# A change to a kernel

A Trainium2 kernel in Tile for eight cores. Each change is traced through the code before it is run; then its result is given, and at the end why.

## The inputs

From the reference program:

~~~python
D_MODEL = 1024
BATCH = 1
SEQ = 512
DEPTH = 1
GRID_W = 64
HEAD_DIM = 64
N_Q_HEADS = 8
N_KV_HEADS = 2
Q_PER_KV = N_Q_HEADS // N_KV_HEADS
ATTN_WIDTH = N_Q_HEADS * HEAD_DIM
KV_WIDTH = N_KV_HEADS * HEAD_DIM
Q_BLOCK = 128
ROPE_THETA = 10000.0
AXIAL_DIM = HEAD_DIM // 2
SSD_D_INNER = D_MODEL
SSD_HEADDIM = 64
SSD_HEADS = SSD_D_INNER // SSD_HEADDIM
SSD_GROUPS = 2
SSD_HEADS_PER_GROUP = SSD_HEADS // SSD_GROUPS
SSD_STATE = 128
CONV_K = 5
CHUNK = 128
CONV_CH = SSD_D_INNER + 2 * SSD_GROUPS * SSD_STATE
N_BRANCH = 2
D_FF = ((8 * D_MODEL // 3 + 255) // 256) * 256
EPS = 1e-6
IN_SPLITS = (ATTN_WIDTH, KV_WIDTH, KV_WIDTH, SSD_D_INNER, CONV_CH, 2 * SSD_HEADS, N_BRANCH * D_MODEL)
D_IN_PROJ = sum(IN_SPLITS)
kernel_name = "hybrid_gqa_ssd_gated_sandwich_block"
_drawn_inputs = setup_float32
def setup_float32(seed: int = 0) -> dict:
    key = jax.random.key(0)
    ks = jax.random.split(key, 24)
    L = DEPTH
    nrm = lambda k, shape, fan_in: jax.random.normal(k, shape, jnp.float32) * fan_in ** -0.5
    gain = lambda k, shape: 1.0 + 0.05 * jax.random.normal(k, shape, jnp.float32)
    dt0 = jnp.exp(jax.random.uniform(ks[6], (2, L, SSD_HEADS), jnp.float32, math.log(1e-3), math.log(1e-1)))
    dt_bias = dt0 + jnp.log(-jnp.expm1(-dt0))
    a_log = jnp.log(jax.random.uniform(ks[7], (2, L, SSD_HEADS), jnp.float32, 1.0, 16.0))
    return {
        "x": jax.random.normal(ks[0], (BATCH, SEQ, D_MODEL), jnp.float32),
        "w_in": nrm(ks[1], (L, D_MODEL, D_IN_PROJ), D_MODEL),
        "q_norm": gain(ks[2], (L, HEAD_DIM)),
        "k_norm": gain(ks[3], (L, HEAD_DIM)),
        "conv_w": nrm(ks[4], (L, CONV_K, CONV_CH), CONV_K),
        "conv_b": 0.02 * jax.random.normal(ks[5], (L, CONV_CH), jnp.float32),
        "dt_bias_f": dt_bias[0],
        "dt_bias_b": dt_bias[1],
        "a_log_f": a_log[0],
        "a_log_b": a_log[1],
        "d_skip": 1.0 + 0.1 * jax.random.normal(ks[8], (L, SSD_HEADS), jnp.float32),
        "ssd_norm": gain(ks[9], (L, SSD_D_INNER)),
        "w_attn_proj": nrm(ks[10], (L, ATTN_WIDTH, D_MODEL), ATTN_WIDTH),
        "w_ssd_proj": nrm(ks[11], (L, SSD_D_INNER, D_MODEL), SSD_D_INNER),
        "w_out": nrm(ks[12], (L, D_MODEL, D_MODEL), D_MODEL),
        "norm1_pre": gain(ks[13], (L, D_MODEL)),
        "norm1_post": gain(ks[14], (L, D_MODEL)),
        "norm2_pre": gain(ks[15], (L, D_MODEL)),
        "norm2_post": gain(ks[16], (L, D_MODEL)),
        "w_gate_up": nrm(ks[17], (L, D_MODEL, 2 * D_FF), D_MODEL),
        "w_down": nrm(ks[18], (L, D_FF, D_MODEL), D_FF),
    }
def setup_float32(seed=0):
    import zlib
    import numpy as np
    out = dict(_drawn_inputs(seed))
    spreads = {}
    factors = {'q_norm': 8.0, 'k_norm': 8.0, 'conv_b': 2.845}
    for name, (base, spread) in spreads.items():
        noise = np.random.default_rng([zlib.crc32(name.encode()), seed]).standard_normal(out[name].shape)
        drawn = base * np.exp(spread * noise) if base else spread * noise
        out[name] = __import__('jax').numpy.asarray(drawn.astype(out[name].dtype))
    for name, factor in factors.items():
        out[name] = (out[name] * factor).astype(out[name].dtype)
    return out
def setup_inputs():
    return {k: jnp.asarray(v).astype(jnp.bfloat16) for k, v in setup_float32(0).items()}
~~~

## The kernel

This version passes the check below. Parts that the changes do not touch are left out, as marked.

~~~python
import numpy as np
import ml_dtypes
import concourse.bass as bass
from concourse import mybir
F32 = mybir.dt.float32
BF = mybir.dt.bfloat16
ALU = mybir.AluOpType
ACT = mybir.ActivationFunctionType
AX = mybir.AxisListType
GROUPS = [list(range(8))]
EPS = 1e-6
def input_shard_spec():
    return {}
def _consts():
    p = np.arange(128)
    mf = (p[:, None] <= p[None, :]).astype(float)
    mb = (p[:, None] >= p[None, :]).astype(float)
    sel = np.zeros((128, 4, 128))
    for h in range(4):
        sel[h * 3:h * 3 + 3, h, :] = 1.0
    inv = 10000.0 ** (-np.arange(0, 32, 2, dtype=np.float32) / 32)
    ang = np.zeros((128, 4, 2, 16), np.float32)
# ... lines 23 to 30 left out
def kernel(tc, ins, outs):
    nc = tc.nc
    pe, dve, act, pool, sp = nc.tensor, nc.vector, nc.scalar, nc.gpsimd, nc.sync
# ... lines 34 to 41 left out
    with (tc.sbuf_pool(name="sb", bufs=1) as sb, tc.psum_pool(name="ps", bufs=8) as ps,
          tc.manual_schedule(engines={mybir.EngineType.Activation, mybir.EngineType.PE,
                                      mybir.EngineType.DVE, mybir.EngineType.Pool})):
        def T(shape, dt, name, tag=None):
            return sb.tile(shape, dt, name=name, tag=tag or name)
        def P(shape=(128, 512), dt=F32, tag="bank"):
            return ps.tile(list(shape), dt, name=tag, tag=tag, bufs=6 if tag == "bank" else 2)
        def A():
            return P(tag="acc")
        rga = T([128, 8, 64], BF, "rga")
        rgs = T([128, 8, 64], BF, "rgs")
        ry = T([128, 8, 64], BF, "ry")
        ra = T([128, 8, 64], BF, "ra")
        hall = [T([128, 8, 2, 64], BF, f"hall{j}") for j in range(4)]
        rpart = [T([128, 8, 2, 64], BF, f"rpart{j}") for j in range(4)]
        rout = T([128, 8, 512], BF, "rout")
        shared = [rga, rgs, ry, ra] + hall + rpart + [rout]
        def tmp(name):
            return sb.tile([128, 512], F32, name=name, tag="tmp", bufs=4)
        zero = T([128, 512], BF, "zero")
        dve.memset(zero[:], 0.0)
        def warm(n):
            b = P()
            for _ in range(n):
                pe.matmul(b[:], lhsT=zero[:, 0:128], rhs=zero[:], start=True, stop=True)
        xs = [T([128, 1024], BF, f"x{t}", f"big{t}") for t in range(4)]
        for t in range(4):
            sp.dma_start(out=xs[t][:], in_=x[t * 128:(t + 1) * 128, :])
        cb = T([128, 1280], BF, "cb")
        cf = T([128, 256], F32, "cf")
        pool.dma_start(out=cb[:, 0:256], in_=cb_d[:, 0:256])
        pr = T([64, 128], BF, "pr")
        prn = T([32, 128], BF, "prn")
        dve.memset(pr[32:64, :], 0.0)
        sp.dma_start(out=pr[0:8, :], in_=ins["norm1_pre"][0].rearrange("(a b) -> a b", b=128))
        gqk = T([128, 2, 64], BF, "gqk")
        pool.dma_start(out=gqk[:, 0, :], in_=ins["q_norm"][0].partition_broadcast(128))
        pool.dma_start(out=gqk[:, 1, :], in_=ins["k_norm"][0].partition_broadcast(128))
# ... lines 80 to 89 left out
        for h in range(2):
            pool.dma_start(out=dsk[h * 64:(h + 1) * 64, :],
                           in_=ins["d_skip"][0, bass.ds(pid * 2 + h, 1)].partition_broadcast(64))
        def wcols(tile, dst, off, n, eng=sp):
            eng.dma_start(out=tile[:, :, dst:dst + n],
                          in_=w_in[:, bass.ds(off, n)].rearrange("(k p) c -> p k c", p=128))
# ... lines 96 to 100 left out
        wga = T([128, 8, 128], BF, "wga")
# ... lines 102 to 124 left out
        xo = T([64, 1024], BF, "xo")
# ... lines 126 to 128 left out
        sp.dma_start(out=wsp[:], in_=ins["w_ssd_proj"][0].rearrange("(k p) c -> p k c", p=128))
        sp.dma_start(out=xo[:], in_=x[bass.ds(pid * 64, 64), :])
        sp.dma_start(out=wo[:], in_=ins["w_out"][0].rearrange("(k p) c -> p k c", p=128))
        wgu = ins["w_gate_up"][0]
        sp.dma_start(out=wg[:], in_=wgu[:, bass.ds(pid * 352, 352)].rearrange("(k p) c -> p k c", p=128))
        sp.dma_start(out=wu[:], in_=wgu[:, bass.ds(2816 + pid * 352, 352)].rearrange("(k p) c -> p k c", p=128))
        wdn = ins["w_down"][0]
        sp.dma_start(out=wd[:, 0:2, :], in_=wdn[bass.ds(pid * 352, 256), :].rearrange("(k p) c -> p k c", p=128))
        sp.dma_start(out=wd[0:96, 2, :], in_=wdn[bass.ds(pid * 352 + 256, 96), :])
        ident, ones, triF, triB, bigF, bigB = (cb[:, i * 128:(i + 1) * 128] for i in range(6))
        sel = cb[0:12, 768:1280].rearrange("p (h m) -> p h m", h=4)
        cosv, sinv = (cf[:, 128 * i:128 + 128 * i].rearrange("p (b a i) -> p b a i", b=4, a=2)
                      for i in range(2))
        epst = T([128, 1], F32, "epst")
        dve.memset(epst[:], EPS)
        LNEXP, SILU, EXP = "natural_log_exp_and_others", "silu_and_others", "exp_and_others"
        def rsqrt(dst, src, scale, n):
            v = sb.tile([128, 64], F32, name="rsq", tag="rsq", bufs=4)
            act.activation(v[:, 0:n], src, ACT.Ln, scale=scale, bias=epst[:])
            act.activation(dst, v[:, 0:n], ACT.Exp, scale=-0.5)
# ... lines 149 to 163 left out
        sst = T([128, 4], F32, "sst")
        rst = T([128, 4], F32, "rst")
        drs = T([128, 4, 128], BF, "drs")
        warm(12)
        def squares(t):
            scr = tmp("scr")[:].bitcast(BF)
            act.activation(scr[:, 0:512], xs[t][:, 0:512], ACT.Square, accum_out=ssq[:, t, 0:1])
            dve.scalar_tensor_tensor(scr[:, 512:1024], xs[t][:, 512:1024], 1.0, xs[t][:, 512:1024],
                                     ALU.mult, ALU.mult, accum_out=ssq[:, t, 1:2])
        def scales(p):
            q = slice(2 * p, 2 * p + 2)
            dve.tensor_tensor(sst[:, q], ssq[:, q, 0], ssq[:, q, 1], ALU.add)
            rsqrt(rst[:, q], sst[:, q], 1.0 / 1024, 2)
        def diags(p):
            for t in (2 * p, 2 * p + 1):
                dve.tensor_scalar(drs[:, t, :], ident, rst[:, t:t + 1], None, ALU.mult)
        squares(0)
        squares(1)
        scales(0)
        squares(2)
        diags(0)
        g1 = T([128, 8], F32, "g1")
        tp = P((128, 8), BF)
        pe.transpose(tp[:], pr[0:8, :], ident[0:8, 0:8])
        dve.tensor_copy(g1[:], tp[:])
        squares(3)
        xT = T([128, 8, 512], BF, "xT")
        xb = [P() if k < 6 else A() for k in range(8)]
        def flip_x(p):
            for k in range(8):
                for t in (2 * p, 2 * p + 1):
                    pe.matmul(xb[k][:, t * 128:(t + 1) * 128], lhsT=xs[t][:, k * 128:(k + 1) * 128], rhs=drs[:, t, :],
                              start=True, stop=True)
        def evac_x(p, ks):
            n = slice(256 * p, 256 * p + 256)
            for k in ks:
                if k % 2 == 0:
                    dve.tensor_scalar(xT[:, k, n], xb[k][:, n], g1[:, k:k + 1], None, ALU.mult)
                else:
                    act.activation(xT[:, k, n], xb[k][:, n], ACT.Copy, scale=g1[:, k:k + 1])
        flip_x(0)
        evac_x(0, range(4))
        scales(1)
        evac_x(0, (5, 7))
        diags(1)
        flip_x(1)
        evac_x(0, (4, 6))
        evac_x(1, range(8))
        act.activation(ea[:], p4[:, 1, :], ACT.Exp)
        dskf = T([128, 1], F32, "dskf")
        pool.tensor_copy(dskf[:], dsk[:])
        prT = T([128, 64], F32, "prT")
        tp = P((128, 64), BF)
        pe.transpose(tp[:], pr[:], ident[0:64, 0:64])
        dve.tensor_copy(prT[:, 40:60], tp[:, 40:60])
        v1 = T([128, 4, 64], BF, "v1")
        dtr = T([128, 4, 4], F32, "dtr")
        stk = T([128, 4, 384], BF, "stk")
        qb = []
        for hb in range(2):
# ... lines 224 to 230 left out
        H = []
        for hb in range(2):
            v = qb[hb]
            bs = slice(2 * hb, 2 * hb + 2)
            sq = T([128, 2, 2, 64], F32, f"sq{hb}")
            qkv = v[:, :, 0:128].rearrange("p b (j d) -> p b j d", j=2)
            act.activation(sq[:], qkv, ACT.Square)
            act.activation(v1[:, bs, :], v[:, :, 128:192], ACT.Copy)
            t1 = T([128, 2, 2, 64], F32, f"qc{hb}")
            t2 = T([128, 2, 128], F32, f"qs{hb}")
            dve.tensor_tensor(t1[:], qkv, cosg[:, bs], ALU.mult)
# ... lines 242 to 244 left out
                dve.tensor_tensor(ov[:, :, :, h, :], rv[:, :, :, 1 - h, :], gv[:, :, :, h, :], ALU.mult)
            dve.tensor_tensor(dtr[:, bs, :], v[:, :, 192:196], p4[:, 0:1, :].broadcast_to([128, 2, 4]), ALU.add)
            H.append((bs, sq, t1, t2, ov))
        dt = T([128, 4, 4], F32, "dt")
        dta = T([128, 4, 4], F32, "dta")
        R_ = []
        for hb in range(2):
# ... lines 252 to 263 left out
        for hb in range(2):
# ... lines 265 to 273 left out
        for sv, qf in H:
            dve.tensor_tensor(sv[:, :, :, 1, :], qf[:], sv[:, :, :, 0, :], ALU.subtract)
        def proj(w):
            b = P()
            for k in range(8):
                pe.matmul(b[:], lhsT=w[:, k, :], rhs=xT[:, k, :], start=(k == 0), stop=(k == 7))
            return b
# ... lines 281 to 286 left out
        def convproj(j):
            b = proj((wx, wB, wC)[j])
            u = T([128, 516], BF, f"u{'xBC'[j]}")
            pool.memset(u[:, 0:2], 0.0)
            pool.memset(u[:, 514:516], 0.0)
            if j == 1:
                dve.tensor_copy(u[:, 2:514], b[:])
            else:
                act.activation(u[:, 2:514], b[:], ACT.Copy)
            us.append(u)
        def split3(src, nm):
            a3 = T([128, 4, 4, 3], BF, nm)
            r = [src] + [T([128, 4, 4], F32, f"{nm}r{i}") for i in range(2)]
            for i in range(3):
                dve.tensor_copy(a3[:, :, :, i], r[i][:])
                if i < 2:
                    dve.tensor_tensor(r[i + 1][:], r[i][:], a3[:, :, :, i], ALU.subtract)
            return a3
# ... lines 305 to 314 left out
        QQ = T([128, 512], BF, "QQ")
        KK = T([128, 512], BF, "KK")
        QL = T([64, 512], BF, "QL")
# ... lines 318 to 320 left out
        convproj(2)
        d3 = split3(adt, "d3")
        apos = T([128, 4, 4], F32, "apos")
        R = T([12, 512], BF, "R")
        abig = [T([128, 4, 128], F32, f"abig{c}", ["wx", "cosg", "sing", None][c]) for c in range(4)]
        def cumsums():
            cs = P()
            csv = cs[:, 0:48].rearrange("p (b h c) -> p b h c", b=4, h=4)
            for d, tri in ((0, triF), (1, triB)):
                h = slice(2 * d, 2 * d + 2)
                pe.matmul(csv[:, :, h, :], lhsT=tri, rhs=d3[:, :, h, :], start=True, stop=False)
                for j in range(1, 4) if d else range(3):
                    o_, n = (slice(0, j), j) if d else (slice(j + 1, 4), 3 - j)
                    pe.matmul(csv[:, o_, h, :], lhsT=ones, rhs=d3[:, j:j + 1, h, :].broadcast_to([128, n, 2, 3]),
                              start=False, stop=(j == 2 + d))
            dve.tensor_reduce(apos[:], csv, AX.X, ALU.add)
            for c in (2, 0, 3, 1):
                pool.tensor_tensor(abig[c][:], (bigB if c >= 2 else bigF).unsqueeze(1).broadcast_to([128, 4, 128]),
                                   apos[:, :, c].unsqueeze(2).broadcast_to([128, 4, 128]), ALU.subtract)
            return split3(apos, "a3")
        def rows(a3):
            rT = P((12, 512), BF)
            for b in range(4):
                pe.transpose(rT[:, b * 128:(b + 1) * 128], a3[:, b, :, :].rearrange("p h s -> p (h s)"), ident)
            dve.tensor_copy(R[:], rT[:])
# ... lines 346 to 348 left out
        ptT = [None] * 4
        def score(b):
            n = slice(b * 128, b * 128 + 128)
            s = P()
            pe.matmul(s[:], lhsT=QQ[:, n], rhs=KK[:], start=True, stop=False)
            pe.matmul(s[:], lhsT=QL[:, n], rhs=KK[0:64, :], start=False, stop=True)
            negm = T([128, 1], F32, f"negm{b}")
            dve.tensor_reduce(negm[:], s[:], AX.X, ALU.max, negate=True)
            pb = T([128, 512], BF, f"pb{b}")
            psum = T([128, 1], F32, f"psum{b}")
            act.activation(pb[:], s[:], ACT.Exp, bias=negm[:], accum_out=psum[:])
            pbs[b] = pb, psum
        def soft(b):
            pb, psum = pbs[b]
            dve.reciprocal(psum[:], psum[:])
            dve.tensor_scalar(pb[:], pb[:], psum[:], None, ALU.mult)
        def flip(b):
            pt_ = P((128, 512), BF)
            for c in range(4):
                pe.transpose(pt_[:, c * 128:(c + 1) * 128], pbs[b][0][:, c * 128:(c + 1) * 128], ident)
            pT = T([128, 512], BF, f"pT{b}")
            dve.tensor_copy(pT[:], pt_[:])
            ptT[b] = pT
        def pv(b):
            for c in range(4):
                pe.matmul(o[0:64, b * 128:b * 128 + 128], lhsT=v1[:, c, :], rhs=ptT[b][:, c * 128:(c + 1) * 128],
                          start=(c == 0), stop=(c == 3))
        def convmm(j):
            c = P()
            for tap in range(5):
                pe.matmul(c[:], lhsT=diag[:, j * 5 + tap, :], rhs=us[j][:, tap:tap + 512],
                          start=(tap == 0), stop=(tap == 4))
            cps[j] = c
        def convact(j):
            s = T([128, 512], BF, f"s{'xBC'[j]}")
            act.activation(s[:], cps[j][:], ACT.Silu, bias=prT[:, 57 + j:58 + j])
            conv[j] = s
        with tc.collective(replica_groups=GROUPS, shared_outs=[t[:] for t in shared], sems=14) as cc:
            A2A = "R P S F -> S P R F"
            score(0)
            score(1)
            convmm(1)
            a3 = cumsums()
            score(2)
            soft(0)
            score(3)
            soft(1)
            rows(a3)
            convmm(2)
            o = A()
            flip(0)
            act.preload_act_table_set(SILU)
# ... lines 401 to 410 left out
            pv(1)
            def decay(h):
                banks = []
                for d in (1, 0):
                    c = 2 * d + h
                    al = P()
                    pe.matmul(al[:], lhsT=sel[:, c, :], rhs=R[:], start=True, stop=True)
                    df = tmp("df")
                    dve.tensor_tensor(df[:], al[:], abig[c][:].rearrange("p b l -> p (b l)"), ALU.add)
                    banks.append((al, df))
                return banks
            CBs = []
            for b in range(4):
                s = P()
                pe.matmul(s[:], lhsT=conv[1][:, b * 128:(b + 1) * 128], rhs=conv[2][:], start=True, stop=True)
# ... lines 426 to 429 left out
                    dve.tensor_copy(t[:], s[:])
                CBs.append(t)
            flip(3)
            xcT = conv[0]
            xp = P((128, 512), BF)
            for b in range(4):
                pe.transpose(xp[:, b * 128:(b + 1) * 128], xcT[:, b * 128:(b + 1) * 128], ident)
            pv(2)
            banks0 = decay(0)
            xd = []
            for d in range(2):
                t = T([128, 4, 2, 64], BF, f"xd{d}")
                dve.tensor_tensor(t[:], xp[:].rearrange("p (b h f) -> p b h f", b=4, h=2),
                                  dt[:, :, 2 * d:2 * d + 2].unsqueeze(3).broadcast_to([128, 4, 2, 64]), ALU.mult)
                xd.append(t)
            banks1 = decay(1)
            pv(3)
            y = A()
            pe.matmul(y[:], lhsT=ddsk[:], rhs=xcT[:], start=True, stop=False)
            def decays(h, banks, E):
                (bb, db), (bf, df) = banks
                for b in range(4):
                    n = 128 * b
                    e = E[:, 640 * b:640 * b + 640]
                    if b > 0:
                        act.activation(e[:, 0:n], bb[:, 0:n], ACT.Exp, scale=-1.0, bias=apos[:, b, 2 + h:3 + h])
                    if b < 3:
                        act.activation(e[:, n + 256:640], bf[:, n + 128:512], ACT.Exp, scale=-1.0,
                                       bias=apos[:, b, h:h + 1])
                    if b == 1:
                        for d, bk in ((0, db), (1, df)):
                            act.activation(E[:].rearrange("p (b f) -> p b f", b=4)[:, :, 128 * d:128 * d + 128],
                                           bk[:].rearrange("p (b l) -> p b l", b=4), ACT.Exp, scale=-1.0)
            def mix(h, E):
                for b in range(4):
                    n = 128 * b
                    e = E[:, 640 * b:640 * b + 640]
                    m = sb.tile([128, 640], BF, name="m", tag="m", bufs=4)
                    dve.tensor_tensor(m[:, 0:n + 128], e[:, 0:n + 128], CBs[b][:, 0:n + 128], ALU.mult)
                    dve.tensor_tensor(m[:, n + 128:640], e[:, n + 128:640], CBs[b][:, n:512], ALU.mult)
                    pe.matmul(y[64 * h:64 * h + 64, n:512], lhsT=xd[0][:, b, h, :], rhs=m[:, n + 128:640],
                              start=False, stop=False)
                    pe.matmul(y[64 * h:64 * h + 64, 0:n + 128], lhsT=xd[1][:, b, h, :], rhs=m[:, 0:n + 128],
                              start=False, stop=(b == 3))
            def gate_act(i, b, dst):
                th = T([128, 512], BF, f"th{i}")
                act.activation(th[:], b[:], ACT.Tanh, scale=0.5)
                g = T([128, 8, 64], BF, f"g{i}")
                dve.tensor_scalar(g[:].rearrange("p s f -> p (s f)"), th[:], 0.5, 0.5, ALU.mult, ALU.add)
                inc = cc.remote_dma_broadcast_einops(dst[:], g[:], remote_sem=cc.sems[i], rearrange=A2A)
                cc.wait_inc(cc.sems[i], inc, acquire=[dst[:]])
            E0, E1 = (T([128, 3072], BF, f"E{h}") for h in range(2))
            decays(0, banks0, E0)
            zb = proj(wz)
            def wide(t):
                return t[:].rearrange("p s f -> p (s f)")
            xoT = T([128, 8, 64], BF, "xoT", "pT1")
            tp = P((128, 512), BF)
            for k in range(8):
                pe.transpose(tp[:, k * 64:(k + 1) * 64], xo[:, k * 128:(k + 1) * 128], ident[0:64, 0:64])
            act.activation(wide(xoT), tp[:], ACT.Copy)
            gT = T([128, 32], F32, "gT")
            gTb = T([128, 32], BF, "gTb")
            tp = P((128, 32), BF)
            pe.transpose(tp[:], prn[:], ident[0:32, 0:32])
            dve.tensor_copy(gT[:], tp[:])
            dve.tensor_copy(gTb[:], tp[:])
            ao = T([64, 8, 64], BF, "ao")
            act.activation(ao[:].rearrange("p s f -> p (s f)"), o[0:64, :], ACT.Copy)
            inc = sum(cc.remote_dma_broadcast_einops(ra[64 * j:64 * j + 64], ao[:], remote_sem=cc.sems[2],
                                                     rearrange=A2A) for j in range(2))
            cc.wait_inc(cc.sems[2], inc, acquire=[ra[:]])
            ga_ = proj(wga)
            mix(0, E0)
            decays(1, banks1, E1)
            tz = T([128, 512], BF, "tz")
            sz = T([128, 512], BF, "sz")
            act.activation(tz[:], zb[:], ACT.Tanh, scale=0.5)
            dve.scalar_tensor_tensor(sz[:], tz[:], 1.0, zb[:], ALU.add, ALU.mult)
            gate_act(0, ga_, rga)
            gs_ = proj(wgs)
            mix(1, E1)
            gate_act(1, gs_, rgs)
            aps = [None, None]
            def attn_proj():
                aps[:] = [P(), P()]
                for c in range(4):
                    for k in range(8):
                        for h in range(2):
                            p_ = slice(64 * h, 64 * h + 64)
                            pe.matmul(aps[h][:, c * 64:(c + 1) * 64], lhsT=wap[p_, k, c * 128:c * 128 + 128],
                                      rhs=ra[p_, k, :], start=(k == 0), stop=(k == 7))
            yz = T([128, 8, 64], BF, "yz", "pb3")
            dve.scalar_tensor_tensor(yz[:].rearrange("p s f -> p (s f)"), y[:], 0.5, sz[:], ALU.mult, ALU.mult)
            attn_proj()
            act.preload_act_table_set(LNEXP)
            inc = cc.remote_dma_broadcast_einops(ry[:], yz[:], remote_sem=cc.sems[3], rearrange=A2A)
            cc.wait_inc(cc.sems[3], inc, acquire=[ry[:]])
            def rsums(b, src, k):
                pe.matmul(b[:, 0:64], lhsT=ones, rhs=src[:, k, :], start=(k == 0), stop=(k == 7))
            def rstd_of(b, nm):
                rb = T([128, 64], BF, f"rstdb{nm}")
                rsqrt(rb[:], b[:, 0:64], 1.0 / 1024, 64)
                return rb[:].unsqueeze(1)
            def gain(c, h, src=None):
                c = c - 8 + 4 * h
                return (src or gT)[:, c:c + 4].unsqueeze(2).broadcast_to([128, 4, 64])
            def bank4(b):
                return b[:, 0:256].rearrange("p (s f) -> p s f", s=4)
            def bank3(b):
                return b[:].rearrange("p (s f) -> p s f", s=8)
            def half_(t, h):
                return t[:, 4 * h:4 * h + 4, :]
            def project(w, rhs, h, b=None, cs=range(4)):
                b = b or P()
                for c in cs:
                    for k in range(8):
                        pe.matmul(b[:, c * 64:(c + 1) * 64], lhsT=w[:, k, (4 * h + c) * 128:(4 * h + c) * 128 + 128],
                                  rhs=rhs[:, k, :], start=(k == 0), stop=(k == 7))
                return b
# ... lines 550 to 596 left out
                dve.tensor_tensor(half_(xg, h), half_(x1, h), gain(16, h), ALU.mult)
            warm(5)
            rr = rstd_of(b, "2").broadcast_to([128, 2, 64])
            h2 = [T([128, 2, 64], BF, f"h2{j}") for j in range(4)]
            for j in range(4):
                dve.tensor_tensor(h2[j][:], xg[:, 2 * j:2 * j + 2, :], rr, ALU.mult)
                inc = cc.remote_dma_broadcast_einops(
                    hall[j][:].rearrange("p r k f -> p r (k f)"), h2[j][:].rearrange("p k f -> p (k f)"),
                    remote_sem=cc.sems[4 + j], repeat="R P F -> S P R F")
                cc.wait_inc(cc.sems[4 + j], inc, acquire=[hall[j][:]])
            act.preload_act_table_set(SILU)
            gu = [P() for _ in range(6)]
            def gate_up(k, m):
                n = 128 if m < 2 else 96
                for q, w in ((0, wg), (3, wu)):
                    pe.matmul(gu[q + m][0:n, :], lhsT=w[:, k, m * 128:m * 128 + n], rhs=hall[k // 2][:, :, k % 2, :],
                              start=(k == 0), stop=(k == 7))
# ... lines 614 to 622 left out
                act.activation(sg[0:n, :], gu[m][0:n, :], ACT.Silu)
                dve.tensor_tensor(fa[0:n, m, :], gu[3 + m][0:n, :], sg[0:n, :], ALU.mult)
            act.preload_act_table_set(LNEXP)
            pt = [T([128, 8, 2, 64], BF, f"pt{j}", f"big{j}") for j in range(4)]
            def down(bk, c, m):
                n = 128 if m < 2 else 96
                pe.matmul(bk[:], lhsT=wd[0:n, m, c * 128:(c + 1) * 128], rhs=fa[0:n, m, :],
                          start=(m == 0), stop=(m == 2))
            dbs = [A(), A()] + [P() for _ in range(6)]
            order = ([(c, m) for m in range(2) for c in range(2)] + [(2, 0), (3, 0), (0, 2), (1, 2), (2, 1), (3, 1), (2, 2), (3, 2)]
                     + [(c, m) for c in range(4, 8) for m in range(3)])
            for c, m in order:
                down(dbs[c], c, m)
                if m < 2:
                    continue
                dst = pt[c // 2][:, :, c % 2, :]
                if c % 2 == 0:
                    act.activation(dst, bank3(dbs[c]), ACT.Copy)
                else:
                    dve.tensor_copy(dst, bank3(dbs[c]))
                    j = c // 2
                    inc = cc.remote_dma_broadcast_einops(
                        rpart[j][:].rearrange("p r k f -> p r (k f)"), pt[j][:].rearrange("p s k f -> p s (k f)"),
                        remote_sem=cc.sems[8 + j], rearrange=A2A)
                    cc.wait_inc(cc.sems[8 + j], inc, acquire=[rpart[j][:]])
            s3 = T([128, 8, 64], BF, "s3", "qf1")
            fg = tmp("fg")[:].rearrange("p (s f) -> p s f", s=8)
            oT = T([128, 8, 64], BF, "oT", "sq0")
            b = A()
            for j in range(4):
                f = P((128, 128))
                n = slice(0, 128)
                for r in range(8):
                    pe.matmul(f[:, n], lhsT=ident, rhs=rpart[j][:, r, :, :].rearrange("p k f -> p (k f)"),
                              start=(r == 0), stop=(r == 7))
                act.activation(s3[:, 2 * j:2 * j + 2, :].rearrange("p s f -> p (s f)"), f[:, n], ACT.Square)
                dve.tensor_tensor(fg[:, 2 * j:2 * j + 2, :], f[:, n].rearrange("p (s f) -> p s f", s=2),
                                  gT[:, 16 + 2 * j:18 + 2 * j].unsqueeze(2).broadcast_to([128, 2, 64]), ALU.mult)
                for k in (2 * j, 2 * j + 1):
                    rsums(b, s3, k)
            rr = rstd_of(b, "3").broadcast_to(B4)
            for h in range(2):
                dve.tensor_tensor(half_(fg, h), half_(fg, h), rr, ALU.mult)
                dve.tensor_tensor(half_(oT, h), half_(fg, h), half_(x1, h), ALU.add)
            fo = T([128, 512], BF, "fo", "pT2")
            tp = P((128, 512), BF)
            for j in range(2):
                h = slice(64 * j, 64 * j + 64)
                for k in range(4):
                    pe.transpose(tp[h, k * 128:(k + 1) * 128], oT[:, j * 4 + k, :], ident)
                if j == 0:
                    act.activation(fo[h, :], tp[h, :], ACT.Copy)
                else:
                    dve.tensor_copy(fo[h, :], tp[h, :])
                inc = cc.remote_dma_broadcast_einops(rout[h], fo[h, :], remote_sem=cc.sems[12 + j],
                                                     repeat="R P F -> S P R F")
                cc.wait_inc(cc.sems[12 + j], inc, acquire=[rout[h]])
                sp.dma_start(out=out[:, j * 512:(j + 1) * 512].rearrange("(r p) f -> p r f", p=64), in_=rout[h])
~~~

## The check

Each version is built for the chip and then run in the instruction-level simulator with its race detector on. The run must end, and the outputs must be finite and agree with the reference within bounds. A version can fail by a data race, a semaphore race, a deadlock, NaN or inf, wrong values, a read of memory that it has not written, or a refusal by the build. The simulator fills memory that was never written with NaN and refuses most reads of bytes that still belong to an earlier tile. Tile gives a tile its slot at its first write; tiles of one tag take their slots in the order in which the code first writes them, while other ready work may be reordered; a deadlock over slots is found when the kernel is built.

## Change 1, to the kernel above

~~~diff
--- before.py
+++ after.py
@@ -53,9 +53,9 @@
         ry = T([128, 8, 64], BF, "ry")
         ra = T([128, 8, 64], BF, "ra")
         hall = [T([128, 8, 2, 64], BF, f"hall{j}") for j in range(4)]
-        rpart = [T([128, 8, 2, 64], BF, f"rpart{j}") for j in range(4)]
-        rout = T([128, 8, 512], BF, "rout")
-        shared = [rga, rgs, ry, ra] + hall + rpart + [rout]
+        rpart = [T([128, 8, 2 if j < 3 else 1, 64], BF, f"rpart{j}") for j in range(5)]
+        rout = [T([128, 8, 256], BF, f"rout{j}") for j in range(2)]
+        shared = [rga, rgs, ry, ra] + hall + rpart + rout
         def tmp(name):
             return sb.tile([128, 512], F32, name=name, tag="tmp", bufs=4)
         zero = T([128, 512], BF, "zero")
@@ -135,6 +135,10 @@
         wdn = ins["w_down"][0]
         sp.dma_start(out=wd[:, 0:2, :], in_=wdn[bass.ds(pid * 352, 256), :].rearrange("(k p) c -> p k c", p=128))
         sp.dma_start(out=wd[0:96, 2, :], in_=wdn[bass.ds(pid * 352 + 256, 96), :])
+        gpost = T([128, 512], BF, "gpost")
+        for h in range(2):
+            sp.dma_start(out=gpost[64 * h:64 * h + 64, :],
+                         in_=ins["norm2_post"][0][512 * h:512 * h + 512].partition_broadcast(64))
         ident, ones, triF, triB, bigF, bigB = (cb[:, i * 128:(i + 1) * 128] for i in range(6))
         sel = cb[0:12, 768:1280].rearrange("p (h m) -> p h m", h=4)
         cosv, sinv = (cf[:, 128 * i:128 + 128 * i].rearrange("p (b a i) -> p b a i", b=4, a=2)
@@ -164,7 +168,7 @@
         sst = T([128, 4], F32, "sst")
         rst = T([128, 4], F32, "rst")
         drs = T([128, 4, 128], BF, "drs")
-        warm(12)
+        warm(10)
         def squares(t):
             scr = tmp("scr")[:].bitcast(BF)
             act.activation(scr[:, 0:512], xs[t][:, 0:512], ACT.Square, accum_out=ssq[:, t, 0:1])
@@ -182,10 +186,6 @@
         scales(0)
         squares(2)
         diags(0)
-        g1 = T([128, 8], F32, "g1")
-        tp = P((128, 8), BF)
-        pe.transpose(tp[:], pr[0:8, :], ident[0:8, 0:8])
-        dve.tensor_copy(g1[:], tp[:])
         squares(3)
         xT = T([128, 8, 512], BF, "xT")
         xb = [P() if k < 6 else A() for k in range(8)]
@@ -202,12 +202,15 @@
                 else:
                     act.activation(xT[:, k, n], xb[k][:, n], ACT.Copy, scale=g1[:, k:k + 1])
         flip_x(0)
+        g1 = T([128, 8], F32, "g1")
+        tp = P((128, 8), BF)
+        pe.transpose(tp[:], pr[0:8, :], ident[0:8, 0:8])
+        dve.tensor_copy(g1[:], tp[:])
+        scales(1)
         evac_x(0, range(4))
-        scales(1)
-        evac_x(0, (5, 7))
         diags(1)
+        evac_x(0, range(4, 8))
         flip_x(1)
-        evac_x(0, (4, 6))
         evac_x(1, range(8))
         act.activation(ea[:], p4[:, 1, :], ACT.Exp)
         dskf = T([128, 1], F32, "dskf")
@@ -235,7 +238,6 @@
             sq = T([128, 2, 2, 64], F32, f"sq{hb}")
             qkv = v[:, :, 0:128].rearrange("p b (j d) -> p b j d", j=2)
             act.activation(sq[:], qkv, ACT.Square)
-            act.activation(v1[:, bs, :], v[:, :, 128:192], ACT.Copy)
             t1 = T([128, 2, 2, 64], F32, f"qc{hb}")
             t2 = T([128, 2, 128], F32, f"qs{hb}")
             dve.tensor_tensor(t1[:], qkv, cosg[:, bs], ALU.mult)
@@ -245,6 +247,8 @@
                 dve.tensor_tensor(ov[:, :, :, h, :], rv[:, :, :, 1 - h, :], gv[:, :, :, h, :], ALU.mult)
             dve.tensor_tensor(dtr[:, bs, :], v[:, :, 192:196], p4[:, 0:1, :].broadcast_to([128, 2, 4]), ALU.add)
             H.append((bs, sq, t1, t2, ov))
+        for hb in range(2):
+            act.activation(v1[:, 2 * hb:2 * hb + 2, :], qb[hb][:, :, 128:192], ACT.Copy)
         dt = T([128, 4, 4], F32, "dt")
         dta = T([128, 4, 4], F32, "dta")
         R_ = []
@@ -321,6 +325,10 @@
         convproj(2)
         d3 = split3(adt, "d3")
         apos = T([128, 4, 4], F32, "apos")
+        adts = T([128, 4, 4], F32, "adts")
+        lndt = T([128, 4, 4], F32, "lndt")
+        dve.tensor_scalar(lndt[:], dt[:], 1e-37, None, ALU.max)
+        act.activation(lndt[:], lndt[:], ACT.Ln)
         R = T([12, 512], BF, "R")
         abig = [T([128, 4, 128], F32, f"abig{c}", ["wx", "cosg", "sing", None][c]) for c in range(4)]
         def cumsums():
@@ -334,9 +342,10 @@
                     pe.matmul(csv[:, o_, h, :], lhsT=ones, rhs=d3[:, j:j + 1, h, :].broadcast_to([128, n, 2, 3]),
                               start=False, stop=(j == 2 + d))
             dve.tensor_reduce(apos[:], csv, AX.X, ALU.add)
+            dve.tensor_tensor(adts[:], apos[:], lndt[:], ALU.add)
             for c in (2, 0, 3, 1):
                 pool.tensor_tensor(abig[c][:], (bigB if c >= 2 else bigF).unsqueeze(1).broadcast_to([128, 4, 128]),
-                                   apos[:, :, c].unsqueeze(2).broadcast_to([128, 4, 128]), ALU.subtract)
+                                   adts[:, :, c].unsqueeze(2).broadcast_to([128, 4, 128]), ALU.subtract)
             return split3(apos, "a3")
         def rows(a3):
             rT = P((12, 512), BF)
@@ -383,18 +392,18 @@
             s = T([128, 512], BF, f"s{'xBC'[j]}")
             act.activation(s[:], cps[j][:], ACT.Silu, bias=prT[:, 57 + j:58 + j])
             conv[j] = s
-        with tc.collective(replica_groups=GROUPS, shared_outs=[t[:] for t in shared], sems=14) as cc:
+        with tc.collective(replica_groups=GROUPS, shared_outs=[t[:] for t in shared], sems=15) as cc:
             A2A = "R P S F -> S P R F"
             score(0)
             score(1)
+            score(2)
+            score(3)
             convmm(1)
+            soft(0)
             a3 = cumsums()
-            score(2)
-            soft(0)
-            score(3)
             soft(1)
+            convmm(2)
             rows(a3)
-            convmm(2)
             o = A()
             flip(0)
             act.preload_act_table_set(SILU)
@@ -419,6 +428,7 @@
                     dve.tensor_tensor(df[:], al[:], abig[c][:].rearrange("p b l -> p (b l)"), ALU.add)
                     banks.append((al, df))
                 return banks
+            banks0 = decay(0)
             CBs = []
             for b in range(4):
                 s = P()
@@ -430,46 +440,42 @@
                     dve.tensor_copy(t[:], s[:])
                 CBs.append(t)
             flip(3)
+            pv(2)
             xcT = conv[0]
             xp = P((128, 512), BF)
             for b in range(4):
                 pe.transpose(xp[:, b * 128:(b + 1) * 128], xcT[:, b * 128:(b + 1) * 128], ident)
-            pv(2)
-            banks0 = decay(0)
-            xd = []
-            for d in range(2):
-                t = T([128, 4, 2, 64], BF, f"xd{d}")
-                dve.tensor_tensor(t[:], xp[:].rearrange("p (b h f) -> p b h f", b=4, h=2),
-                                  dt[:, :, 2 * d:2 * d + 2].unsqueeze(3).broadcast_to([128, 4, 2, 64]), ALU.mult)
-                xd.append(t)
+            xd = T([128, 512], BF, "xd")
+            dve.tensor_copy(xd[:], xp[:])
             banks1 = decay(1)
             pv(3)
             y = A()
             pe.matmul(y[:], lhsT=ddsk[:], rhs=xcT[:], start=True, stop=False)
             def decays(h, banks, E):
                 (bb, db), (bf, df) = banks
+                ef = T([128, 512], BF, f"ef{h}", f"pb{h}")
+                dg = E[:].rearrange("p (b f) -> p b f", b=4)[:, :, 0:128]
+                def diagonal():
+                    act.activation(dg, db[:].rearrange("p (b l) -> p b l", b=4), ACT.Exp, scale=-1.0)
+                    act.activation(ef[:], df[:], ACT.Exp, scale=-1.0)
+                    dve.tensor_tensor(dg, dg, ef[:].rearrange("p (b l) -> p b l", b=4), ALU.add)
+                if h:
+                    diagonal()
                 for b in range(4):
                     n = 128 * b
-                    e = E[:, 640 * b:640 * b + 640]
+                    e = E[:, 512 * b:512 * b + 512]
                     if b > 0:
-                        act.activation(e[:, 0:n], bb[:, 0:n], ACT.Exp, scale=-1.0, bias=apos[:, b, 2 + h:3 + h])
+                        act.activation(e[:, 0:n], bb[:, 0:n], ACT.Exp, scale=-1.0, bias=adts[:, b, 2 + h:3 + h])
                     if b < 3:
-                        act.activation(e[:, n + 256:640], bf[:, n + 128:512], ACT.Exp, scale=-1.0,
-                                       bias=apos[:, b, h:h + 1])
-                    if b == 1:
-                        for d, bk in ((0, db), (1, df)):
-                            act.activation(E[:].rearrange("p (b f) -> p b f", b=4)[:, :, 128 * d:128 * d + 128],
-                                           bk[:].rearrange("p (b l) -> p b l", b=4), ACT.Exp, scale=-1.0)
+                        act.activation(e[:, n + 128:512], bf[:, n + 128:512], ACT.Exp, scale=-1.0,
+                                       bias=adts[:, b, h:h + 1])
+                    if b == 1 and not h:
+                        diagonal()
             def mix(h, E):
                 for b in range(4):
-                    n = 128 * b
-                    e = E[:, 640 * b:640 * b + 640]
-                    m = sb.tile([128, 640], BF, name="m", tag="m", bufs=4)
-                    dve.tensor_tensor(m[:, 0:n + 128], e[:, 0:n + 128], CBs[b][:, 0:n + 128], ALU.mult)
-                    dve.tensor_tensor(m[:, n + 128:640], e[:, n + 128:640], CBs[b][:, n:512], ALU.mult)
-                    pe.matmul(y[64 * h:64 * h + 64, n:512], lhsT=xd[0][:, b, h, :], rhs=m[:, n + 128:640],
-                              start=False, stop=False)
-                    pe.matmul(y[64 * h:64 * h + 64, 0:n + 128], lhsT=xd[1][:, b, h, :], rhs=m[:, 0:n + 128],
+                    m = sb.tile([128, 512], BF, name="m", tag="m", bufs=4)
+                    dve.tensor_tensor(m[:], E[:, 512 * b:512 * b + 512], CBs[b][:], ALU.mult)
+                    pe.matmul(y[64 * h:64 * h + 64, :], lhsT=xd[:, b * 128 + h * 64:b * 128 + h * 64 + 64], rhs=m[:],
                               start=False, stop=(b == 3))
             def gate_act(i, b, dst):
                 th = T([128, 512], BF, f"th{i}")
@@ -478,38 +484,36 @@
                 dve.tensor_scalar(g[:].rearrange("p s f -> p (s f)"), th[:], 0.5, 0.5, ALU.mult, ALU.add)
                 inc = cc.remote_dma_broadcast_einops(dst[:], g[:], remote_sem=cc.sems[i], rearrange=A2A)
                 cc.wait_inc(cc.sems[i], inc, acquire=[dst[:]])
-            E0, E1 = (T([128, 3072], BF, f"E{h}") for h in range(2))
+            E0, E1 = (T([128, 2560], BF, f"E{h}") for h in range(2))
             decays(0, banks0, E0)
             zb = proj(wz)
-            def wide(t):
-                return t[:].rearrange("p s f -> p (s f)")
-            xoT = T([128, 8, 64], BF, "xoT", "pT1")
-            tp = P((128, 512), BF)
-            for k in range(8):
-                pe.transpose(tp[:, k * 64:(k + 1) * 64], xo[:, k * 128:(k + 1) * 128], ident[0:64, 0:64])
-            act.activation(wide(xoT), tp[:], ACT.Copy)
-            gT = T([128, 32], F32, "gT")
-            gTb = T([128, 32], BF, "gTb")
-            tp = P((128, 32), BF)
-            pe.transpose(tp[:], prn[:], ident[0:32, 0:32])
-            dve.tensor_copy(gT[:], tp[:])
-            dve.tensor_copy(gTb[:], tp[:])
             ao = T([64, 8, 64], BF, "ao")
             act.activation(ao[:].rearrange("p s f -> p (s f)"), o[0:64, :], ACT.Copy)
             inc = sum(cc.remote_dma_broadcast_einops(ra[64 * j:64 * j + 64], ao[:], remote_sem=cc.sems[2],
                                                      rearrange=A2A) for j in range(2))
             cc.wait_inc(cc.sems[2], inc, acquire=[ra[:]])
-            ga_ = proj(wga)
-            mix(0, E0)
-            decays(1, banks1, E1)
             tz = T([128, 512], BF, "tz")
             sz = T([128, 512], BF, "sz")
             act.activation(tz[:], zb[:], ACT.Tanh, scale=0.5)
+            def wide(t):
+                return t[:].rearrange("p s f -> p (s f)")
+            xoT = T([128, 8, 64], BF, "xoT", "pT1")
+            tpx = P((128, 512), BF)
+            for k in range(8):
+                pe.transpose(tpx[:, k * 64:(k + 1) * 64], xo[:, k * 128:(k + 1) * 128], ident[0:64, 0:64])
+            gT = T([128, 32], F32, "gT")
+            gTb = T([128, 32], BF, "gTb")
+            tpg = P((128, 32), BF)
+            pe.transpose(tpg[:], prn[:], ident[0:32, 0:32])
+            mix(0, E0)
             dve.scalar_tensor_tensor(sz[:], tz[:], 1.0, zb[:], ALU.add, ALU.mult)
-            gate_act(0, ga_, rga)
+            dve.tensor_copy(wide(xoT), tpx[:])
+            dve.tensor_copy(gT[:], tpg[:])
+            dve.tensor_copy(gTb[:], tpg[:])
+            ga_ = proj(wga)
+            decays(1, banks1, E1)
             gs_ = proj(wgs)
             mix(1, E1)
-            gate_act(1, gs_, rgs)
             aps = [None, None]
             def attn_proj():
                 aps[:] = [P(), P()]
@@ -521,10 +525,12 @@
                                       rhs=ra[p_, k, :], start=(k == 0), stop=(k == 7))
             yz = T([128, 8, 64], BF, "yz", "pb3")
             dve.scalar_tensor_tensor(yz[:].rearrange("p s f -> p (s f)"), y[:], 0.5, sz[:], ALU.mult, ALU.mult)
+            inc = cc.remote_dma_broadcast_einops(ry[:], yz[:], remote_sem=cc.sems[3], rearrange=A2A)
+            cc.wait_inc(cc.sems[3], inc, acquire=[ry[:]])
+            gate_act(0, ga_, rga)
+            gate_act(1, gs_, rgs)
             attn_proj()
             act.preload_act_table_set(LNEXP)
-            inc = cc.remote_dma_broadcast_einops(ry[:], yz[:], remote_sem=cc.sems[3], rearrange=A2A)
-            cc.wait_inc(cc.sems[3], inc, acquire=[ry[:]])
             def rsums(b, src, k):
                 pe.matmul(b[:, 0:64], lhsT=ones, rhs=src[:, k, :], start=(k == 0), stop=(k == 7))
             def rstd_of(b, nm):
@@ -597,6 +603,13 @@
                 dve.tensor_tensor(half_(xg, h), half_(x1, h), gain(16, h), ALU.mult)
             warm(5)
             rr = rstd_of(b, "2").broadcast_to([128, 2, 64])
+            fold = T([128, 128], F32, "fold")
+            pool.tensor_copy(fold[:], ident)
+            id32 = T([128, 128], F32, "id32")
+            pool.tensor_copy(id32[:], ident)
+            for h in range(2):
+                q = slice(64 * h, 64 * h + 64)
+                pool.tensor_copy(fold[q, 64 - 64 * h:128 - 64 * h], ident[q, q])
             h2 = [T([128, 2, 64], BF, f"h2{j}") for j in range(4)]
             for j in range(4):
                 dve.tensor_tensor(h2[j][:], xg[:, 2 * j:2 * j + 2, :], rr, ALU.mult)
@@ -604,6 +617,12 @@
                     hall[j][:].rearrange("p r k f -> p r (k f)"), h2[j][:].rearrange("p k f -> p (k f)"),
                     remote_sem=cc.sems[4 + j], repeat="R P F -> S P R F")
                 cc.wait_inc(cc.sems[4 + j], inc, acquire=[hall[j][:]])
+            x1t = T([128, 512], F32, "x1t", "abig3")
+            xb_ = A()
+            for c in range(8):
+                q = slice(64 * (c // 4), 64 * (c // 4) + 64)
+                pe.matmul(xb_[q, (c % 4) * 128:(c % 4) * 128 + 128], lhsT=x1[:, c, :], rhs=id32[:], start=True, stop=True)
+            dve.tensor_copy(x1t[:], xb_[:])
             act.preload_act_table_set(SILU)
             gu = [P() for _ in range(6)]
             def gate_up(k, m):
@@ -623,58 +642,65 @@
                 act.activation(sg[0:n, :], gu[m][0:n, :], ACT.Silu)
                 dve.tensor_tensor(fa[0:n, m, :], gu[3 + m][0:n, :], sg[0:n, :], ALU.mult)
             act.preload_act_table_set(LNEXP)
-            pt = [T([128, 8, 2, 64], BF, f"pt{j}", f"big{j}") for j in range(4)]
+            pt = [T([128, 8, 2, 64], BF, f"pt{j}", f"big{j}") for j in range(3)]
+            pt += [T([128, 8, 1, 64], BF, f"pt{j}", ["th0", "th1"][j - 3]) for j in (3, 4)]
             def down(bk, c, m):
                 n = 128 if m < 2 else 96
                 pe.matmul(bk[:], lhsT=wd[0:n, m, c * 128:(c + 1) * 128], rhs=fa[0:n, m, :],
                           start=(m == 0), stop=(m == 2))
             dbs = [A(), A()] + [P() for _ in range(6)]
-            order = ([(c, m) for m in range(2) for c in range(2)] + [(2, 0), (3, 0), (0, 2), (1, 2), (2, 1), (3, 1), (2, 2), (3, 2)]
-                     + [(c, m) for c in range(4, 8) for m in range(3)])
+            pieces = [(0, 4), (1, 5), (2, 6), (3,), (7,)]
+            cs_ = [c for p in pieces for c in p]
+            order = ([(0, 0), (4, 0), (0, 1), (4, 1), (1, 0), (5, 0), (0, 2), (4, 2), (1, 1), (5, 1), (1, 2), (5, 2)]
+                     + [(c, m) for c in cs_[4:] for m in range(3)])
+            bank_of = dict(zip(cs_, dbs))
             for c, m in order:
-                down(dbs[c], c, m)
+                down(bank_of[c], c, m)
                 if m < 2:
                     continue
-                dst = pt[c // 2][:, :, c % 2, :]
-                if c % 2 == 0:
-                    act.activation(dst, bank3(dbs[c]), ACT.Copy)
+                j = next(j for j, p in enumerate(pieces) if c in p)
+                i = pieces[j].index(c)
+                dst = pt[j][:, :, i, :]
+                if cs_.index(c) % 2 == 0:
+                    act.activation(dst, bank3(bank_of[c]), ACT.Copy)
                 else:
-                    dve.tensor_copy(dst, bank3(dbs[c]))
-                    j = c // 2
+                    dve.tensor_copy(dst, bank3(bank_of[c]))
+                if i == len(pieces[j]) - 1:
                     inc = cc.remote_dma_broadcast_einops(
                         rpart[j][:].rearrange("p r k f -> p r (k f)"), pt[j][:].rearrange("p s k f -> p s (k f)"),
                         remote_sem=cc.sems[8 + j], rearrange=A2A)
                     cc.wait_inc(cc.sems[8 + j], inc, acquire=[rpart[j][:]])
-            s3 = T([128, 8, 64], BF, "s3", "qf1")
-            fg = tmp("fg")[:].rearrange("p (s f) -> p s f", s=8)
-            oT = T([128, 8, 64], BF, "oT", "sq0")
-            b = A()
-            for j in range(4):
-                f = P((128, 128))
-                n = slice(0, 128)
-                for r in range(8):
-                    pe.matmul(f[:, n], lhsT=ident, rhs=rpart[j][:, r, :, :].rearrange("p k f -> p (k f)"),
-                              start=(r == 0), stop=(r == 7))
-                act.activation(s3[:, 2 * j:2 * j + 2, :].rearrange("p s f -> p (s f)"), f[:, n], ACT.Square)
-                dve.tensor_tensor(fg[:, 2 * j:2 * j + 2, :], f[:, n].rearrange("p (s f) -> p s f", s=2),
-                                  gT[:, 16 + 2 * j:18 + 2 * j].unsqueeze(2).broadcast_to([128, 2, 64]), ALU.mult)
-                for k in (2 * j, 2 * j + 1):
-                    rsums(b, s3, k)
-            rr = rstd_of(b, "3").broadcast_to(B4)
-            for h in range(2):
-                dve.tensor_tensor(half_(fg, h), half_(fg, h), rr, ALU.mult)
-                dve.tensor_tensor(half_(oT, h), half_(fg, h), half_(x1, h), ALU.add)
+            ssp = T([128, 4], F32, "ssp")
+            dead = T([128, 512], BF, "dead", "qf1")
+            fg = tmp("fg")
+            tot = A()
+            col = [None] * 4
+            for j, p in enumerate(pieces):
+                for i, c in enumerate(p):
+                    q = slice(64 * (c // 4), 64 * (c // 4) + 64)
+                    n = slice((c % 4) * 128, (c % 4) * 128 + 128)
+                    f = col[c % 4] = col[c % 4] or P((128, 128))
+                    for r in range(8):
+                        pe.matmul(f[q, :], lhsT=rpart[j][:, r, i, :], rhs=ident, start=(r == 0), stop=(r == 7))
+                if j == 3:
+                    continue
+                k = min(j, 3)
+                n = slice(k * 128, k * 128 + 128)
+                act.activation(dead[:, n], col[k][:], ACT.Square, accum_out=ssp[:, k:k + 1])
+                dve.tensor_tensor(fg[:, n], col[k][:], gpost[:, n], ALU.mult)
+                if k:
+                    pe.matmul(tot[:, 0:1], lhsT=fold[:], rhs=ssp[:, k - 1:k], start=(k == 1), stop=False)
+            pe.matmul(tot[:, 0:1], lhsT=fold[:], rhs=ssp[:, 3:4], start=False, stop=True)
+            rr = T([128, 1], F32, "rrf")
+            rsqrt(rr[:], tot[:, 0:1], 1.0 / 1024, 1)
             fo = T([128, 512], BF, "fo", "pT2")
-            tp = P((128, 512), BF)
             for j in range(2):
-                h = slice(64 * j, 64 * j + 64)
-                for k in range(4):
-                    pe.transpose(tp[h, k * 128:(k + 1) * 128], oT[:, j * 4 + k, :], ident)
-                if j == 0:
-                    act.activation(fo[h, :], tp[h, :], ACT.Copy)
-                else:
-                    dve.tensor_copy(fo[h, :], tp[h, :])
-                inc = cc.remote_dma_broadcast_einops(rout[h], fo[h, :], remote_sem=cc.sems[12 + j],
+                n = slice(256 * j, 256 * j + 256)
+                dve.scalar_tensor_tensor(fo[:, n], fg[:, n], rr[:], x1t[:, n], ALU.mult, ALU.add)
+                inc = cc.remote_dma_broadcast_einops(rout[j][:], fo[:, n], remote_sem=cc.sems[13 + j],
                                                      repeat="R P F -> S P R F")
-                cc.wait_inc(cc.sems[12 + j], inc, acquire=[rout[h]])
-                sp.dma_start(out=out[:, j * 512:(j + 1) * 512].rearrange("(r p) f -> p r f", p=64), in_=rout[h])
+                cc.wait_inc(cc.sems[13 + j], inc, acquire=[rout[j][:]])
+                for h in range(2):
+                    (sp if h == 0 else act).dma_start(
+                        out=out[:, 512 * h + 256 * j:512 * h + 256 * j + 256].rearrange("(r p) f -> p r f", p=64),
+                        in_=rout[j][64 * h:64 * h + 64])
~~~

### Trace

1. Hunks in order.
 - `rpart` becomes five tiles (three with 2 blocks, two with 1). `rout` becomes two [128, 8, 256] tiles.
 - `gpost` is new, loaded by two SP DMAs.
 - `warm(12)` becomes `warm(10)`.
 - The `g1` block (tile, `tp = P((128, 8), BF)`, transpose, copy) moves from before `squares(3)` to after `flip_x(0)`. `scales(1)`, `diags(1)`, `flip_x(1)` and the `evac_x` calls are reordered. Tags "bank" and "acc" are touched.
 - The `v1` copies move into their own loop.
 - `adts` and `lndt` are new; `abig` is built from `adts`.
 - `sems` goes from 14 to 15. Score, soft, convmm and rows are reordered, and `decay(0)` moves before the CB loop.
 - `xd` becomes one tile. `E` shrinks to 2560 columns with 512 used per block. `ef{h}` takes tag `pb{h}`.
 - `xoT`, `gT`, the gates and the `ry` send are reordered.
 - `fold`, `id32`, `x1t` (tag `abig3`) and `xb_` are new.
 - The down projection, its five sends, the final norm and the output stores are rewritten.

2. The send buffers and semaphores. `cc.sems[8 + j]` for j = 0..4 gives 8 to 12, and `cc.sems[13 + j]` gives 13 and 14. With 0 to 3 for `rga`, `rgs`, `ra` and `ry` and 4 to 7 for `hall`, that is 0 to 14, which `sems=15` covers. No index serves two streams except 2, whose two sends are summed into one `wait_inc`.

3. `gpost`: h = 0 writes partitions 0:64 with gains 0:512, and h = 1 writes 64:128 with 512:1024. The whole tile is written before `fg` uses it.

4. The `g1` move: which slots does the pool hold when the new transpose is reached? The pool line is `bufs=6 if tag == "bank" else 2`, and `P()` defaults to tag "bank". The line `xb = [P() if k < 6 else A() for k in range(8)]` makes `xb[0]` to `xb[5]` six bank tiles and `xb[6]`, `xb[7]` the two acc tiles. `flip_x(0)` runs k = 0 with t = 0, 1, which first-writes `xb[0]` (bank slot 1 of 6). The middle trip k = 3 first-writes `xb[3]` (the fourth). k = 5 first-writes `xb[5]` (the sixth), and k = 6, 7 take both acc slots. The warm tile came before them and is released after its matmuls.

5. The next statement is `tp = P((128, 8), BF)`, then `pe.transpose(tp[:], pr[0:8, :], ident[0:8, 0:8])`. Counted from `xb[0]`, this is the seventh bank tile in first-write order. It can have a slot only when one of `xb[0..5]` (or an older tile, but those already gave way to the six) is released. Can any of them be released before `tp` is written?

6. A tile's release depends on all its accessors. `xb[0]` is read by `evac_x(0, range(4))` and again by `evac_x(1, range(8))`, and written again by `flip_x(1)`. The first reader is `dve.tensor_scalar(xT[:, k, n], xb[k][:, n], g1[:, k:k + 1], ...)`, which reads `g1`. Odd k reads `g1` too, through `scale=g1[:, k:k + 1]`. The only writer of `g1` shown is `dve.tensor_copy(g1[:], tp[:])`, which needs the transpose into `tp`. The cycle is: `tp` slot, release of an `xb` tile, `evac_x`, `g1`, `tp`.

7. Could the transpose go ahead of the flips? Tiles of one tag are first written in code order, so `tp` cannot overtake `xb[0..5]`. PE is also in the `manual_schedule` set. Could an `xb` tile need no evacuation? All eight are evacuated for both halves, and all of those reads take `g1`. `flip_x(1)`, itself an accessor of every `xb`, stands after `tp` on PE. In the earlier version `tp` was written before `flip_x(0)` and its copy released the slot, so the sixth `xb` tile could have it. That order is what the hunk removes. The cycle does not depend on timing.

8. The scores: four `s` banks, then `convmm(1)` and `cs`, make six. Each `s` is freed by its own Exp, which needs nothing from the later ones. No cycle is visible there; lines 401 to 410 are left out.

9. The decay algebra: the old factor was exp(-(al + big - apos)), multiplied by dt through `xd`. The new one is exp(-(al + big - apos - lndt)), which carries dt inside. The biases change to `adts` as well, so off-diagonal blocks agree. `ALU.max` with 1e-37 keeps Ln finite.

10. The `E` layout: `dg` takes columns 640b to 640b+128, which is 512b + 128b, the diagonal of block b. Block b = 1 writes 512:640 backward and 768:1024 forward, and the diagonal covers 640:768. For b = 0 the forward part starts at 128; for b = 3 the backward part ends at 1920 and the diagonal ends at 2048. All 2048 columns read by `mix` are written. `diagonal()` for h = 0 comes at b = 1, before `mix(0, E0)`.

11. Banks there: four `al`, `zb` and `tpx` make six; `tpg` waits on the two `al` of head 0, which `decays(0)` frees earlier in the code. `ga_` takes the other. This closes.

12. The down order: `cs_` is 0, 4, 1, 5, 2, 6, 3, 7, mapped to two acc banks and six banks. The first writes occur in that order, with m = 0, 1, 2 each once. `pt3` and `pt4` fit the `th0` and `th1` tags at 1024 bytes per partition.

13. The final sums: j = 0 fills `ssp` column 0. k = 1 opens `tot` with column 0, k = 2 adds column 1, j = 4 (k = 3) adds column 2, and the last line adds column 3. `fold` is the identity plus the half-swapping identity, so each partition gets both halves. `fold` and `id32` are float32 operands in SBUF. The dtype of `x1` is left out, so the `id32` product's operand match is not settled.

14. Weighing. Steps 4 to 7 give a slot cycle that holds on every schedule: six bank slots are held by tiles whose every release needs `g1`, and `g1` needs a seventh bank slot. It lies early in the kernel and is found when the kernel is built. Nothing else traced is a firm fault. The forecast is a deadlock over the "bank" slots.

Verdict before the run: it deadlocks (chance of passing: 3 in 100).

### Result

The version deadlocked.

~~~text
concourse.bass_interp.DeadlockException: Deadlock detected!
Tile bank_277 (needed by I-278, InstMatmult from kernel.py::207) is waiting for a slot of tag 'bank' (without tag= or offset=, a tile's tag is its name) of pool 'ps' (bufs=6); all of that tag's slots are held by bank_252, bank_253, bank_254, bank_255, bank_256, bank_257.
If the tiles on a line above must be live at the same time, raise bufs= for their tag or give some of them another tag.
Core 0, ins I-279, InstTensorCopy from kernel.py::208 deadlocked waiting for instruction I-278, InstMatmult from kernel.py::207 to complete in instruction I-279
Core 0, ins I-280, InstTensorTensor from kernel.py::179 deadlocked waiting for instruction I-279, InstTensorCopy from kernel.py::208 to start in instruction I-280
Core 0, ins I-282, InstActivation from kernel.py::151 deadlocked waiting for instruction I-280, InstTensorTensor from kernel.py::179 to complete in instruction I-282
Core 0, ins I-283, InstActivation from kernel.py::152 deadlocked waiting for instruction I-282, InstActivation from kernel.py::151 to complete in instruction I-283
Core 0, ins I-284, InstTensorScalarPtr from kernel.py::201 deadlocked waiting for instruction I-279, InstTensorCopy from kernel.py::208 to complete in instruction I-284
Core 0, ins I-284, InstTensorScalarPtr from kernel.py::201 deadlocked waiting for instruction I-280, InstTensorTensor from kernel.py::179 to start in instruction I-284
Core 0, ins I-285, InstActivation from kernel.py::203 deadlocked waiting for instruction I-279, InstTensorCopy from kernel.py::208 to complete in instruction I-285
Core 0, ins I-285, InstActivation from kernel.py::203 deadlocked waiting for instruction I-283, InstActivation from kernel.py::152 to start in instruction I-285
Core 0, ins I-286, InstTensorScalarPtr from kernel.py::201 deadlocked waiting for instruction I-279, InstTensorCopy from kernel.py::208 to complete in instruction I-286
[cut]
~~~

## Why change 1 failed

Another version passed the same check. Against the failing version:

~~~diff
--- before.py
+++ after.py
@@ -64,16 +64,17 @@
             b = P()
             for _ in range(n):
                 pe.matmul(b[:], lhsT=zero[:, 0:128], rhs=zero[:], start=True, stop=True)
+        pr = T([64, 128], BF, "pr")
+        prn = T([32, 128], BF, "prn")
+        dve.memset(pr[32:64, :], 0.0)
         xs = [T([128, 1024], BF, f"x{t}", f"big{t}") for t in range(4)]
         for t in range(4):
             sp.dma_start(out=xs[t][:], in_=x[t * 128:(t + 1) * 128, :])
+            if t == 0:
+                sp.dma_start(out=pr[0:8, :], in_=ins["norm1_pre"][0].rearrange("(a b) -> a b", b=128))
         cb = T([128, 1280], BF, "cb")
         cf = T([128, 256], F32, "cf")
         pool.dma_start(out=cb[:, 0:256], in_=cb_d[:, 0:256])
-        pr = T([64, 128], BF, "pr")
-        prn = T([32, 128], BF, "prn")
-        dve.memset(pr[32:64, :], 0.0)
-        sp.dma_start(out=pr[0:8, :], in_=ins["norm1_pre"][0].rearrange("(a b) -> a b", b=128))
         gqk = T([128, 2, 64], BF, "gqk")
         pool.dma_start(out=gqk[:, 0, :], in_=ins["q_norm"][0].partition_broadcast(128))
         pool.dma_start(out=gqk[:, 1, :], in_=ins["k_norm"][0].partition_broadcast(128))
@@ -186,6 +187,10 @@
         scales(0)
         squares(2)
         diags(0)
+        g1 = T([128, 8], F32, "g1")
+        tp = P((128, 8), BF)
+        pe.transpose(tp[:], pr[0:8, :], ident[0:8, 0:8])
+        dve.tensor_copy(g1[:], tp[:])
         squares(3)
         xT = T([128, 8, 512], BF, "xT")
         xb = [P() if k < 6 else A() for k in range(8)]
@@ -202,10 +207,6 @@
                 else:
                     act.activation(xT[:, k, n], xb[k][:, n], ACT.Copy, scale=g1[:, k:k + 1])
         flip_x(0)
-        g1 = T([128, 8], F32, "g1")
-        tp = P((128, 8), BF)
-        pe.transpose(tp[:], pr[0:8, :], ident[0:8, 0:8])
-        dve.tensor_copy(g1[:], tp[:])
         scales(1)
         evac_x(0, range(4))
         diags(1)
~~~

`flip_x(0)` first writes `xb[0]` to `xb[5]`, which take all six slots of tag "bank". The next PE instruction is the transpose into the moved `tp = P((128, 8), BF)`, a seventh bank tile. The message says `bank_277`, needed by I-278, waits while `bank_252` to `bank_257` hold the slots. By the diff's line numbers, line 207 is the transpose and line 208 the copy into `g1`, so `bank_277` is `tp`; the six holders, numbered in one run, are `xb[0..5]`.

No holder can be released. Every `evac_x` call reads `g1`, through `g1[:, k:k + 1]` on DVE or `scale=g1[:, k:k + 1]` on ACT. `g1` is written only by `dve.tensor_copy(g1[:], tp[:])`, which is I-279, waiting for I-278. `flip_x(1)`, also an accessor of every `xb`, stands after `tp` on PE.

The rule: a slot frees only after all its tile's accessors, and tiles of one tag are first written in code order. It comes from the check's text and Tile's slot rules; the message names the slots.

In the passing kernel `tp` is written and copied before the flips, so its slot, like the warm tile's, comes free for an `xb` tile. Hunks 2 and 3 of the repair restore that place, which cures the cycle. Hunk 1 only brings the `pr` and `prn` tiles, the memset of `pr` and the `pr` load forward; it touches no bank tile.

On a chip. The build stops while the instructions are being ordered, so no program exists and nothing reaches a chip.

The trace in hindsight. Steps 4 to 7 decided it: six `xb` tiles in six slots, `tp` as the seventh, and every evacuation needing `g1`. The named holders and the chain I-278, I-279, I-284 bear this out. The pass of the other version, which keeps the remaining hunks, settles for the simulator the doubts of step 8 (bank pressure, with a stretch left out) and step 13 (the dtype of `x1` against `id32`), and agrees with the closings of steps 2, 3 and 9 to 12. No second fault was named.

To carry over. When a tile's first write is moved past writes that fill its tag, count the slots then held and check whether any holder can be released without the value the moved tile produces.
